# A change to a kernel

A Trainium2 kernel in raw Bass for eight cores. Each change is traced through the code before it is run; then its result is given, and at the end why.

## The inputs

From the reference program:

~~~python
D_MODEL = 1024
BATCH = 8
SEQ = 4096
DEPTH = 1
CHUNK = 64
SUB = 16
N_SUB = CHUNK // SUB
HG_DK = 128
HG_HEADS = D_MODEL // HG_DK
HG_DV = D_MODEL // HG_HEADS
HG_WIDTH = HG_HEADS * HG_DK
HG_VWIDTH = HG_HEADS * HG_DV
CONV_WIDTH = D_MODEL
CONV_TAPS = 31
FFN_HIDDEN = -(-8 * D_MODEL // (3 * 256)) * 256
DEEPNORM_ALPHA = (2 * DEPTH) ** 0.25
DEEPNORM_BETA = (8 * DEPTH) ** -0.25
LN_EPS = 1e-5
IN_WIDTH = 2 * HG_WIDTH + 2 * HG_VWIDTH + 2 * CONV_WIDTH + 2 * D_MODEL
IN_SPLITS = [HG_WIDTH,
             2 * HG_WIDTH,
             2 * HG_WIDTH + HG_VWIDTH,
             2 * HG_WIDTH + 2 * HG_VWIDTH,
             2 * HG_WIDTH + 2 * HG_VWIDTH + CONV_WIDTH,
             2 * HG_WIDTH + 2 * HG_VWIDTH + 2 * CONV_WIDTH,
             2 * HG_WIDTH + 2 * HG_VWIDTH + 2 * CONV_WIDTH + D_MODEL]
kernel_name = "hgrn2_conformer_conv_gated_hybrid"
def setup_inputs(seed: int = 0) -> dict:
    key = jax.random.key(seed)
    ks = jax.random.split(key, 20)
    f32 = jnp.float32
    def nrm(k, shape, scale):
        return jax.random.normal(k, shape, f32) * scale
    return {
        "x": jax.random.normal(ks[0], (BATCH, SEQ, D_MODEL), f32),
        "w_in": nrm(ks[1], (DEPTH, D_MODEL, IN_WIDTH), D_MODEL ** -0.5),
        "lb_param": nrm(ks[2], (DEPTH + 1, HG_WIDTH), 0.1),
        "hg_norm_g": 1.0 + nrm(ks[3], (DEPTH, HG_DV), 0.01),
        "w_hg_out": nrm(ks[4], (DEPTH, HG_VWIDTH, D_MODEL), HG_VWIDTH ** -0.5),
        "conv_w": nrm(ks[5], (DEPTH, CONV_TAPS, CONV_WIDTH), CONV_TAPS ** -0.5),
        "conv_b": nrm(ks[6], (DEPTH, CONV_WIDTH), 0.01),
        "conv_ln_g": 1.0 + nrm(ks[7], (DEPTH, CONV_WIDTH), 0.01),
        "conv_ln_b": nrm(ks[8], (DEPTH, CONV_WIDTH), 0.01),
        "w_conv_out": nrm(ks[9], (DEPTH, CONV_WIDTH, D_MODEL), CONV_WIDTH ** -0.5),
        "w_out": nrm(ks[10], (DEPTH, D_MODEL, D_MODEL), D_MODEL ** -0.5 * DEEPNORM_BETA),
        "ln1_g": 1.0 + nrm(ks[11], (DEPTH, D_MODEL), 0.01),
        "ln1_b": nrm(ks[12], (DEPTH, D_MODEL), 0.01),
        "w_ffn_in": nrm(ks[13], (DEPTH, D_MODEL, 2 * FFN_HIDDEN), D_MODEL ** -0.5),
        "w_ffn_out": nrm(ks[14], (DEPTH, FFN_HIDDEN, D_MODEL), FFN_HIDDEN ** -0.5 * DEEPNORM_BETA),
        "ln2_g": 1.0 + nrm(ks[15], (DEPTH, D_MODEL), 0.01),
        "ln2_b": nrm(ks[16], (DEPTH, D_MODEL), 0.01),
    }
~~~

## The kernel

This version passes the check below. Parts that the changes do not touch are left out, as marked.

~~~python
import numpy as np
from contextlib import ExitStack
import concourse.bass as bass
import concourse.mybir as mybir
from concourse.bass_utils import run_bass_kernel_spmd
F32 = mybir.dt.float32
BF16 = mybir.dt.bfloat16
AF = mybir.ActivationFunctionType
ALU = mybir.AluOpType
D = 1024
NH = 8
FFN = 2816
# ... lines 13 to 19 left out
TS = 512
NT = SEQ // TS
NB = SEQ // 128
NSTEP = 4 * NT
TW = 158
CG = 16
UW = 33
PAGE = 128
NW1 = 12
# ... lines 29 to 35 stand in the diff
         (("P1", 0), ("P3", 2), ("P7", 0), ("P5", 1), ("P2", 0), ("P6", 0), ("P4", 0)) if n >= back]
F1SEQ += [("P3", NPB - 2), ("P5", NPB - 1), ("P3", NPB - 1)]
RAWAT = {"P1": 0, "P2": 1, "P4": 2}
# ... lines 39 to 45 stand in the diff
CSTEPS = NSTEP - 4
def conv_plan():
    units = []
# ... lines 49 to 89 left out
class Sbuf:
# ... lines 91 to 95 left out
    def at(self, name, off, shape, dt):
        nb = 4 if dt == F32 else 2
# ... lines 98 to 104 left out
def build_nc():
    nc = bass.Bass("TRN2", target_bir_lowering=False)
    def din(name, shape):
        return nc.dram_tensor(name, shape, F32, kind="ExternalInput").ap()
# ... lines 109 to 120 left out
    ws_d = nc.dram_tensor("ws", [128, (NWS + KH) * 512], BF16).ap()
    xtb_d = nc.dram_tensor("xtb", [NT, 128, 8, TS], BF16).ap()
# ... lines 123 to 127 left out
    A = Sbuf(nc)
    es = ExitStack()
    with es:
# ... lines 131 to 146 left out
        slots = [A.at(f"W{i}", wo + i * 8192, [128, 8, 512], BF16) for i in range(5)]
        ro = take(65536)
        xT = A.at("xT", ro, [128, NT, 8, TS], BF16)
# ... lines 150 to 176 left out
        def sub(start, end):
            c = [start]
            def f(name, shape, dt):
                nb = 4 if dt == F32 else 2
# ... lines 181 to 191 left out
        lnt = inR("lnt", [128, 4, D], F32)
# ... lines 193 to 226 left out
        def sem(name):
            return es.enter_context(nc.semaphore(name))
        p_f, p_q, p_t, p_a, p_og, p_k, p_o, p_v, p_m = [sem("p_" + n) for n in ("f", "q", "t", "a", "og", "k", "o", "v", "m")]
        p_g, p_c = sem("p_glu"), sem("p_conv")
        a_x0, a_f, a_q, a_og, a_ln, a_sq, a_v, a_e3, a_e2, a_m1, a_m2 = [
            sem("a_" + n) for n in ("x0", "f", "q", "og", "ln", "sq", "v", "e3", "e2", "m1", "m2")]
        a_sg, a_y, a_lb = sem("a_sg"), sem("a_y"), sem("a_lb")
        d_one, d_w8, d_w0, d_w1, d_x1, d_x2, d_cst, d_lb, d_z, d_smk = [
            sem("d_" + n) for n in ("one", "w8", "w0", "w1", "x1", "x2", "cst", "lb", "z", "smk")]
        d_kt, d_am, d_u, d_sc, d_ot, d_qp, d_k3, d_kb, d_q2, d_on = [
            sem("d_" + n) for n in ("kt", "am", "u", "sc", "ot", "qp", "k3", "kb", "q2", "on")]
        d_gu, d_y, d_u0, d_mk = sem("d_glu"), sem("d_y"), sem("d_u0"), sem("d_mask")
        o_e, o_r = sem("o_e"), sem("o_r")
        m_xw = [sem(f"m_xw{k}") for k in range(8)]
        m_s0 = [sem(f"m_s0{k}") for k in range(4)]
        m_s1 = [sem(f"m_s1{k}") for k in range(4)]
        m_sx1 = [sem(f"m_sx1{k}") for k in range(2)]
        m_sx2 = [sem(f"m_sx2{k}") for k in range(2)]
        m_pp, m_id, m_tab, m_lnt = sem("m_pp"), sem("m_id"), sem("m_tab"), sem("m_lnt")
        m_x = {t: sem(f"m_x{t}") for t in range(3, NT)}
        m_w1 = [sem(f"m_w1{k}") for k in range(5)]
        m_T = [sem(f"m_T{k}") for k in range(2)]
        m_y = [sem(f"m_y{k}") for k in range(3)]
        m_os = sem("m_os")
        m_cw = [sem("m_cw0"), sem("m_cw1")]
# ... lines 252 to 261 left out
        SECT = [("ma", 0), ("mb", 0), ("op", 0), ("m", 1), ("f1", 0)]
        for i in range(1, NT):
            SECT += [("op", i), ("f2", i - 1)] + ([("m", i + 1)] if i + 1 < NT else []) + [("f1", i)]
        SECT += [("f2", NT - 1)]
        def branches(what, j):
            return {"ma": (0,), "mb": (1,), "m": (1, 0) if j < 7 else (0, 1)}[what]
        def rows2(i):
            return (2, 3, 0, 1) if i else (0, 1, 2, 3)
        PUSE, PLIST, PBANK, PBEFORE, last_in = {}, [], {}, {}, {}
        emptied_by = {"a": 0, "d": 0}
        NMA = 18
        ring, f1ring = [0], {}
        def plan_bank(key, who, at=None):
            emptied_by[who] += 1
            n = len(PLIST)
            PUSE[key] = (n, who, emptied_by[who])
            PLIST.append(key)
            if n < NMA:
                b = 6 + n % 2
            else:
                b = (ring[0] if at is None else at) % 8
                ring[0] += at is None
            PBANK[key], PBEFORE[key] = b, last_in.get(b)
            last_in[b] = key
        for sc in SECT:
            i = sc[1]
            if sc[0] in ("ma", "mb", "m"):
                for j in range(8):
# ... lines 290 to 296 stand in the diff
                        plan_bank(("ht", i - 1, j - 3), "d")
            elif sc[0] == "op":
                for tb in range(4):
                    for nb in range(2):
                        plan_bank(("op", i, tb, nb), "d")
                    if tb == 0 and i >= 2:
                        plan_bank(("1P3", i - 1, NPB - 1), "d", f1ring[i - 1] + 3)
# ... lines 304 to 312 left out
            elif sc[0] == "f1":
                for jj in range(NFF):
                    plan_bank(("fg", i, jj), "a")
                    plan_bank(("fu", i, jj), "d")
                    if jj == 13 and i + 2 < NT:
                        plan_bank(("c1", i + 2), "a")
                        plan_bank(("c2", i + 2), "d")
            elif i == 0:
                for nb in range(2):
                    for tb in range(4):
                        plan_bank(("f2", i, tb, nb), "d")
            else:
                r = ring[0]
                ring[0] += 8
                for P in WPROD:
                    for q in range(2):
# ... lines 329 to 335 stand in the diff
            return PUSE[key][0] + 1
        def emptied(key):
# ... lines 338 to 345 left out
        WSEQ, WFINAL = [], []
        for sc in SECT:
# ... lines 348 to 357 left out
            elif sc[0] == "f1":
                for n in range(NPB):
                    WSEQ += [(sc, 10 + n), (sc, 200 + n)]
                    P, k = SUMSEQ[4 * n + 3]
                    WFINAL += [("1P4", i, n), ("1" + P, i, k)]
            elif i == 0:
                WSEQ += [(sc, b) for b in range(21, 27)]
                WFINAL += [("f2", i, 3, k // 3) for k in range(6)]
            else:
# ... lines 367 to 377 stand in the diff
        SLAT, MLAT = {}, {}
        for i in range(1, NT):
# ... lines 380 to 387 left out
        SUMROWS = [(22, 3, 8, "P4", 0), (23, 0, 6, "P4", 5)]
        RAWROWS = {"B11": WPROD.index("P1") * KH, "B21": WPROD.index("P2") * KH, "B22": WPROD.index("P3") * KH, "B12": NWS}
        RAWPARTS = {}
        for k in range(2):
            up, low = RAWROWS[("B11", "B12")[k]], RAWROWS[("B21", "B22")[k]]
            RAWPARTS[21 + 3 * k] = [(0, up, 8)]
            RAWPARTS[22 + 3 * k] = [(0, up + 8, 3), (3, low, 5)]
# ... lines 395 to 401 stand in the diff
        a_p2, d_p2 = sem("a_p2"), sem("d_p2")
        LNSEQ = [("l1", 0, tb) for tb in range(4)]
        for i in range(1, NT):
            LNSEQ += [("l1", i, tb) for tb in range(4)] + [("l2", i - 1, tb) for tb in rows2(i - 1)]
# ... lines 406 to 412 stand in the diff
        d_mx, d_st, d_ln, d_cs, d_cn, d_s1, d_s2, d_b = [
            sem("d_" + n) for n in ("mx", "st", "ln", "cs", "cn", "s1", "s2", "b")]
        d_m2, d_r, d_se = sem("d_m2"), sem("d_r"), sem("d_se")
        o_e0, o_pw, o_nb, o_g, o_b, o_s1, o_s2 = [sem("o_" + n) for n in ("e0", "pw", "nb", "g", "b", "s1", "s2")]
        m_on, m_xT2 = sem("m_on"), sem("m_xT2")
        m_R = [sem(f"m_R{k}") for k in range(2)]
        m_cp = [sem(f"m_cp{k}") for k in range(4)]
        m_o = [sem(f"m_o{k}") for k in range(2)]
        def h_of(i):
            return xT2 if i == NT - 1 else hT
        def hidden_done(e, i):
# ... lines 424 to 426 left out
            else:
                e.wait_ge(p_p2, filled(("1P3", i, NPB - 1)))
                e.wait_ge(*emptied(("1P3", i, NPB - 1)))
# ... lines 430 to 432 left out
        def x_here(e, t):
            if t == 0:
                e.wait_ge(a_x0, 8)
            elif t < 3:
                e.wait_ge((d_x1, d_x2)[t - 1], 2)
            else:
                e.wait_ge(m_x[t], 32)
# ... lines 440 to 451 left out
        def tensor_program(e):
# ... lines 453 to 456 left out
            def c_units(units):
                for u in units:
# ... lines 459 to 462 left out
                    if kind == "g":
                        q, blk = divmod(n, NB)
                        W = slots[SLOT1[8 + q]]
# ... lines 466 to 477 left out
                    else:
# ... lines 479 to 483 left out
                        for gr in range(4):
                            for tail in range(2):
                                for j in range(4):
                                    cl, ti = g * CG + gr * 4 + j, (gr * 4 + j) * TW
                                    inst = e.matmul(
                                        ps[32 * j:32 * j + NB, gr * 128:gr * 128 + (30 if tail else 128)],
                                        lhsT=u_[:, cl // 4, (0 if tail else 1):(0 if tail else 1) + NB, cl % 4],
# ... lines 491 to 499 stand in the diff
                    inst.then_inc(p_p2, 1)
            def w_here(n):
                e.wait_ge(*WARRIVE[n])
                return slots[WSLOT[n]]
            def pair_product(i, P, n):
                key, h = ("1" + P, i, n), h_of(i)
                if P in RAWAT:
                    W = quarter(w_here(WIDX[("f1", i), 10 + n]), RAWAT[P])
                else:
                    g = SUMAT[P, n]
                    W = quarter(w_here(WIDX[("f1", i), 200 + g // 4]), g % 4)
# ... lines 511 to 513 left out
                else:
                    m = {"P5": 0, "P6": 1, "P7": 2, "P4": 3}[P]
                    e.wait_ge(d_ht, 4 * (i - 1) + {"P7": 1, "P5": 2, "P6": 3, "P4": 4}[P])
# ... lines 517 to 533 left out
            def conv_sums(i):
                pa, pb = pbank(("c1", i)), pbank(("c2", i))
                e.wait_ge(*before(("c1", i)))
# ... lines 537 to 544 left out
                    e.matmul(pa, lhsT=ones1024[:], rhs=scb[0][:], start=True, stop=True).then_inc(p_p2, 1)
                    e.matmul(pb, lhsT=ones1024[:], rhs=scb[1][:], start=True, stop=True).then_inc(p_p2, 1)
            def tail(s, k):
# ... lines 548 to 554 stand in the diff
            for _ in range(NWARM):
                e.matmul(pst[:, 3584:3712], lhsT=ones128[:], rhs=ones128[:], start=True, stop=True)
            for kc in range(8):
# ... lines 558 to 671 left out
            for sc in SECT[1:]:
                i = sc[1]
                if sc[0] in ("mb", "m"):
                    for j in range(8):
                        n = WIDX[sc, j]
                        W = w_here(n)
# ... lines 678 to 691 stand in the diff
                            conv_sums(1)
                elif sc[0] == "op":
                    e.wait_ge(d_mx, 8 * (i + 1))
                    Ws = [w_here(WIDX[sc, b]) for b in (8, 9)]
                    for tb in range(4):
                        for nb in range(2):
# ... lines 698 to 703 left out
                elif sc[0] == "f1" and i > 0:
                    for tb in range(4):
                        e.wait_ge(*emptied(("ht", i, tb)))
# ... lines 707 to 710 left out
                elif sc[0] == "f1":
                    halves = True
                    for jj in range(NFF):
                        if jj % 2 == 0:
                            W = w_here(WIDX[sc, 10 + jj // 2])
# ... lines 716 to 722 left out
                        for t0, t1 in ((0, 256), (256, 512)) if jj == 0 and halves else ((0, 512),):
                            if jj == 0:
                                for tb in range(t0 // 128, t1 // 128):
                                    e.wait_ge(*emptied(("ht", i, tb)))
# ... lines 727 to 734 left out
                elif i == 0:
                    for nb in range(2):
                        Ws = [w_here(WIDX[sc, 21 + 3 * nb + g]) for g in range(3)]
                        for tb in range(4):
                            key = ("f2", i, tb, nb)
                            e.wait_ge(*before(key))
                            hidden_done(e, 0)
                            chain(pbank(key), [(actb[:, kc, tb * 128:(tb + 1) * 128], Ws[kc // 8][:, kc % 8, :])
                                               for kc in range(NFF)]).then_inc(p_p2, 1)
                else:
                    for m, P in enumerate(WPROD):
                        for g in range(m * KH // 8, ((m + 1) * KH - 1) // 8 + 1):
                            w_here(WIDX[sc, 100 + g])
                        for q in range(2):
                            key = (P, i, q)
                            e.wait_ge(*before(key))
                            if P == "P1":
                                e.wait_ge(d_ml, MLAT["C22", i, KH // 2])
                                e.wait_ge(*emptied(("1P3", i, KH // 2)))
                            elif P in ("P4", "P2"):
                                hidden_done(e, i)
                            else:
                                e.wait_ge(d_sw, 4 * (i - 1) + {"P6": 2, "P7": 3, "P5": 1, "P3": 4}[P])
                            for kc in range(KH):
                                r = m * KH + kc
                                W = slots[WSLOT[WIDX[sc, 100 + r // 8]]]
# ... lines 761 to 771 left out
        def scalar_program(e):
# ... lines 773 to 795 left out
            def conv_mean(i):
                e.wait_ge(p_p2, filled(("c1", i)))
                if i >= 2:
                    e.wait_ge(d_b, 2 * (i - 1))
                e.activation(out=cmean[:], in_=pbank(("c1", i)), func=AF.Copy).then_inc(a_p2, 1)
# ... lines 801 to 810 left out
            def rows_bf16(i, tb):
                n = 4 * i + tb
                e.wait_ge(d_ln, 2 * n + 2)
                if n >= 2:
                    e.wait_ge(p_p2, filled(("ht", (n - 2) // 4, (n - 2) % 4)))
                e.activation(out=hb[n % 2][:], in_=Rb[i % 2][:, tb, :], func=AF.Copy).then_inc(a_hb, 1)
            def copy_bank(P, i, n):
# ... lines 818 to 822 left out
                elif n >= 1:
                    e.wait_ge(d_ml, MLAT["C11" if P == "P1" else "C21", i, n - 1])
# ... lines 825 to 832 left out
            def gate_psum(i, n):
                e.wait_ge(p_p2, filled(("1P3", i, n)))
                if n >= 1:
                    e.wait_ge(*emptied(("1P3", i, n - 1)))
                e.activation(out=gate12[:], in_=pbank(("1P3", i, n))[:, 0:256], func=AF.Silu).then_inc(a_sl, 1)
            def rows_scaled(i, tb):
                r = Rb[i % 2][:, tb, :]
                e.wait_ge(o_nb, L2AT[i, tb] + 1)
                e.activation(out=r, in_=r, func=AF.Identity, scale=stt_[tb][:, 15:16],
                             bias=stt_[tb][:, 16:17]).then_inc(a_ni, 1)
# ... lines 843 to 849 left out
            for kc in range(8):
                e.wait_ge(m_xw[kc], 16)
                e.activation(out=xT[:, 0, kc, :], in_=stg01[:, kc, 0:512], func=AF.Copy).then_inc(a_x0, 1)
# ... lines 853 to 1021 left out
        def vector_program(e):
            def c_units(units):
                for kind, n in units:
# ... lines 1025 to 1039 left out
                    elif n % 2 == 1:
# ... lines 1041 to 1043 left out
                        e.tensor_scalar(out=yst[n % 3][:, :, ::-1], in0=ps.rearrange("p (a b) -> p a b", a=4), scalar1=0.5,
                                        scalar2=None, op0=ALU.mult, op1=ALU.bypass).then_inc(d_y, 1)
            def conv_shift(i, j):
                e.wait_ge(m_cp[j // 2], 16 * (i + 1))
                e.tensor_scalar(out=conv_scratch(i, 0, j), in0=cpre[:, j, :], scalar1=cb[:, j:j + 1], scalar2=None,
                                op0=ALU.add, op1=ALU.bypass).then_inc(d_cs, 1)
            def conv_var(i):
                m2, var = (scr[4], scr[5]) if i else (scr[0], scr[1])
                e.wait_ge(*emptied(("c1", i)))
                e.tensor_tensor(out=m2[:], in0=cmean[:], in1=cmean[:], op=ALU.mult).then_inc(d_m2, 1)
# ... lines 1054 to 1062 left out
            def row_sums(i):
# ... lines 1064 to 1067 left out
                for tb in range(4):
                    e.wait_ge(*emptied(("ht", i, tb)))
# ... lines 1070 to 1074 left out
            def pair_sums(n):
                k = WIDX[("f1", 0), 10 + n]
                W = slots[WSLOT[k]][:].rearrange("p a b -> p (a b)")
# ... lines 1078 to 1089 left out
            def add_bank(P, i, n):
# ... lines 1091 to 1094 left out
                e.tensor_tensor(out=c[:], in0=c[:], in1=pbank(key), op=ALU.add).then_inc(d_p2, 1)
            def hidden_sum(C, i, n):
# ... lines 1097 to 1099 left out
                e.tensor_tensor(out=actb[:, j, t:t + 256], in0=c[:, 0:256], in1=c[:, 256:512], op=ALU.mult).then_inc(d_ml, 1)
            def hidden_psum(i, n):
                e.wait_ge(a_sl, SLAT["C12", i, n])
                e.tensor_tensor(out=actb[:, 2 * n, 256:512], in0=gate12[:], in1=pbank(("1P3", i, n))[:, 256:512],
                                op=ALU.mult).then_inc(d_p2, 1)
            def conv_norm(i, j):
                e.wait_ge(a_c, 2 * i + 2)
                e.wait_ge(a_cq, 8 * i + 8)
                e.scalar_tensor_tensor(out=cpre[:, j, :], in0=cpre[:, j, :], scalar=cb[:, j:j + 1], in1=cmean[:],
                                       op0=ALU.add, op1=ALU.subtract).then_inc(d_cn, 1)
                e.wait_ge(d_cn, 2 * (8 * i + j) + 1)
                e.tensor_tensor(out=cpre[:, j, :], in0=cpre[:, j, :], in1=crstd[:], op=ALU.mult).then_inc(d_cn, 1)
            def row_stats(what, i, tb):
                n, st, R = LNAT[what, i, tb], stt_[tb], Rb[i % 2]
                if (what, i) == ("l2", NT - 1):
                    e.wait_ge(d_se, 4)
                    e.bn_stats(out=st[:, 6:12], in_=R[:, tb, 512:1024]).then_inc(d_st, 2)
                else:
                    for q in range(2):
                        e.bn_stats(out=st[:, q * 6:q * 6 + 6], in_=R[:, tb, q * 512:(q + 1) * 512]).then_inc(d_st, 1)
                e.wait_ge(d_st, 4 * n - 2)
                e.bn_aggr(out=st[:, 12:14], in_=st[:, 0:12]).then_inc(d_st, 1)
                e.wait_ge(d_st, 4 * n - 1)
                e.tensor_scalar(out=st[:, 14:15], in0=st[:, 13:14], scalar1=(4.0 if what == "l1" else 1.0) * LN_EPS,
                                scalar2=None, op0=ALU.add, op1=ALU.bypass).then_inc(d_st, 1)
            def row_norm(i, tb):
                n, st, r = LNAT["l1", i, tb], stt_[tb], Rb[i % 2][:, tb, :]
                e.wait_ge(m_lnt, 16)
                e.scalar_tensor_tensor(out=r, in0=r, scalar=st[:, 12:13], in1=lnt[:, 0, :], op0=ALU.subtract,
                                       op1=ALU.mult).then_inc(d_ln, 1)
                e.wait_ge(d_ln, 2 * (4 * i + tb) + 1)
                e.wait_ge(o_pw, n)
                e.scalar_tensor_tensor(out=r, in0=r, scalar=st[:, 15:16], in1=lnt[:, 1, :], op0=ALU.mult,
                                       op1=ALU.add).then_inc(d_ln, 1)
            def rows_centred(tb):
                r = Rb[1][:, tb, :]
                e.wait_ge(d_st, 4 * LNAT["l2", NT - 1, tb])
                e.scalar_tensor_tensor(out=r, in0=r, scalar=stt_[tb][:, 12:13], in1=lnt[:, 2, :], op0=ALU.subtract,
                                       op1=ALU.mult).then_inc(d_r, 1)
            def rows_spread(tb, c):
                r = Rb[1][:, tb, c]
                e.wait_ge(o_pw, LNAT["l2", NT - 1, tb])
                e.scalar_tensor_tensor(out=r, in0=r, scalar=stt_[tb][:, 15:16], in1=lnt[:, 3, c], op0=ALU.mult,
                                       op1=ALU.add).then_inc(d_r, 1)
# ... lines 1144 to 1155 left out
            def weight_sum(k):
                T3, T1, T2 = Tsum
                if k == 0:
                    for b in range(21, 27):
                        e.wait_ge(*WARRIVE[WIDX[("f2", 0), b]])
# ... lines 1161 to 1171 left out
                else:
                    e.wait_ge(d_tw, 3)
                    e.wait_ge(p_p2, filled(("f2", 0, 3, 0)))
# ... lines 1175 to 1190 left out
            def part_out(P, i, q):
                key, R = (P, i, q), Rb[i % 2]
# ... lines 1193 to 1373 left out
            for sc in SECT[1:]:
                i = sc[1]
                if sc[0] in ("mb", "m"):
                    for j in range(8):
                        order = branches(sc[0], j)
                        terms = []
                        for k, c in enumerate(order):
# ... lines 1381 to 1383 left out
                            e.scalar_tensor_tensor(out=scr[n % 4][:], in0=scr[n % 4][:], scalar=1.0, in1=pbank(("my", i, j, c)),
                                                   op0=ALU.add, op1=ALU.mult).then_inc(d_p2, 1)
# ... lines 1386 to 1391 left out
                        e.tensor_tensor(out=mixed[:, j, :], in0=terms[0], in1=terms[1], op=ALU.add).then_inc(d_mx, 1)
# ... lines 1393 to 1401 left out
                elif sc[0] == "op":
# ... lines 1403 to 1405 left out
                    R = Rb[i % 2]
                    e.wait_ge(m_R[i % 2], 64 * (i // 2 + 1))
                    for tb in range(4):
                        for nb in range(2):
                            key, r = ("op", i, tb, nb), R[:, tb, nb * 512:(nb + 1) * 512]
                            e.wait_ge(p_p2, filled(key))
                            e.scalar_tensor_tensor(out=r, in0=r, scalar=2.0 * ALPHA, in1=pbank(key), op0=ALU.mult,
                                                   op1=ALU.add).then_inc(d_p2, 1)
# ... lines 1414 to 1444 left out
                elif sc[0] == "f1":
                    nxt = i + 2
                    for jj in range(NFF):
                        e.wait_ge(*emptied(("fg", i, jj)))
                        e.wait_ge(p_p2, filled(("fu", i, jj)))
                        e.tensor_tensor(out=actb[:, jj, :], in0=scr[jj % 3][:], in1=pbank(("fu", i, jj)),
                                        op=ALU.mult).then_inc(d_p2, 1)
# ... lines 1452 to 1462 left out
                else:
                    R = Rb[i % 2]
                    if i == 0:
                        weight_sum(0)
                        weight_sum(1)
                        for nb in range(2):
                            for tb in range(4):
                                key, r = ("f2", i, tb, nb), R[:, tb, nb * 512:(nb + 1) * 512]
                                e.wait_ge(p_p2, filled(key))
                                e.wait_ge(d_ln, 2 * tb + 2)
                                e.wait_ge(a_hb, tb + 1)
                                e.scalar_tensor_tensor(out=r, in0=r, scalar=ALPHA, in1=pbank(key), op0=ALU.mult,
# ... lines 1475 to 1484 stand in the diff
                    else:
                        act_sums(i, (0, 1))
                        for P in WPROD:
                            for q in range(2):
                                part_out(P, i, q)
                                if P == "P1" and q == 1:
                                    act_sums(i, (2,))
# ... lines 1492 to 1498 stand in the diff
                                    tb = q + 2 * (P == "P7")
                                    e.wait_ge(*emptied((P, i, q)))
                                    e.bn_stats(out=stt_[tb][:, 0:6], in_=R[:, tb, 0:512]).then_inc(d_se, 1)
                                if P in ("P5", "P3"):
                                    e.wait_ge(*emptied((P, i, q)))
                                    row_stats("l2", i, q + 2 * (P == "P5"))
# ... lines 1505 to 1522 stand in the diff
                    if b in (2, 9):
                        e.wait_ge(d_w0, 4)
# ... lines 1525 to 1540 left out
            def row_shift(i, tb):
                st = stt_[tb]
                e.wait_ge(o_pw, LNAT["l2", i, tb])
                e.tensor_scalar(out=st[:, 16:17], in0=st[:, 12:13], scalar1=st[:, 15:16], scalar2=-1.0, op0=ALU.mult,
                                op1=ALU.mult).then_inc(o_nb, 1)
            def row_scale(i, tb, c):
                n, r = L2AT[i, tb] + 1, Rb[i % 2][:, tb, c]
                e.wait_ge(a_ni, n)
                e.tensor_tensor(out=r, in0=r, in1=lnt[:, 2, c], op=ALU.mult).then_inc(o_g, 1)
            def row_offset(i, tb, c):
                n, r = L2AT[i, tb] + 1, Rb[i % 2][:, tb, c]
                e.wait_ge(o_g, n)
                e.tensor_tensor(out=r, in0=r, in1=lnt[:, 3, c], op=ALU.add).then_inc(o_b, 1)
# ... lines 1554 to 1557 left out
            for s in range(NSTEP):
                t = s % NT
                glus = sum(u[0] == "g" for u in CUNITS[:len(LEAD) + sum(len(h[w]) for h in CPLAN[:s] for w in h)])
                while xq and 4 + 2 * (10 - len(xq)) < glus:
# ... lines 1562 to 1567 left out
                    e.dma_start(out=xT[:, t_, 4 * k:4 * k + 4, :], in_=xt_d[t_, :, 4 * k:4 * k + 4, :]).then_inc(m_x[t_], 16)
                if s >= 1:
                    e.wait_ge(a_f, s + 1)
                    for _ in range(2):
                        if w1q and (s // NT, glus // NB) >= (0, 0) and \
                                s >= {10: 8, 4: 8, 11: 16, 6: 16}.get(w1q[0][0], 0) and \
                                glus >= {3: 32, 5: 64, 7: 96}.get(w1q[0][0], 0):
# ... lines 1575 to 1581 stand in the diff
                            e.dma_start(out=w2b_d[b, :, k * 2048:(k + 1) * 2048],
                                        in_=w2_d[b, :, k * 2048:(k + 1) * 2048]).then_inc(m_cw[b >= 9], 16)
                        else:
                            h = KH * 256
                            to = list(RAWROWS.values())[b - NCAST] * 512 + k * h
                            of = (b - NCAST) * 2 * h + k * h
                            e.dma_start(out=ws_d[:, to:to + h], in_=w2f_d[:, of:of + h]).then_inc(m_cf, 16)
# ... lines 1589 to 1609 left out
                e.tensor_tensor(out=r[:, :, 0:8:2], in0=E[:, :, 0:8:2], in1=E[:, :, 1:8:2], op=ALU.mult).then_inc(o_r, 1)
                cast(1)
            for sc in SECT[2:]:
# ... lines 1613 to 1620 left out
                elif sc[0] == "f2":
                    whole = slice(0, D)
                    if i == NT - 1:
# ... lines 1624 to 1635 stand in the diff
                            row_shift(i, tb)
                            row_scale(i, tb, whole)
                            row_offset(i, tb, whole)
        def sync_program(e):
            def load_w(n):
                sc, b = WSEQ[n]
                if b >= 100:
                    load_parts(n)
                    return
                c0, c1 = (0, 4096)
                if sc[0] == "f1" and sc[1]:
                    c1 = 3072
                elif sc[0] == "ma":
                    c1 = 2048
                elif sc[0] == "mb":
                    c0 = 2048
                if WPRIOR[n] is not None:
                    slot_free(n)
                if b >= 21:
                    e.wait_ge(m_cf, 16 * 8)
                    for at, row, rows in RAWPARTS[b]:
                        e.dma_start(out=slots[WSLOT[n]][:, at:at + rows, :].rearrange("p a b -> p (a b)"),
# ... lines 1658 to 1664 stand in the diff
                if WSEQ[WPRIOR[n]][0] == ("f2", 0):
                    if WSEQ[WPRIOR[n]][1] in (22, 23):
                        e.wait_ge(m_wt, 32)
                    else:
                        e.wait_ge(d_tw, 3)
                if WSEQ[WPRIOR[n]][0] == ("f1", 0):
                    e.wait_ge(d_fs, 4 * (WSEQ[WPRIOR[n]][1] - 9))
            def load_parts(n):
                w = slots[WSLOT[n]][:].rearrange("p a b -> p (a b)")
                slot_free(n)
                if WSEQ[n][1] >= 200:
                    g = WSEQ[n][1] - 200
                    for k in range(2):
                        e.wait_ge(m_fs[k], 64 * (6 - k))
                    e.dma_start(out=w, in_=wf_d[:, g * 4096:(g + 1) * 4096]).then_inc(m_w[WSLOT[n]], 16)
                else:
                    g = WSEQ[n][1] - 100
                    cols = min(8, NWS - 8 * g) * 512
                    e.wait_ge(m_wt, 32)
                    e.wait_ge(m_wu, 48)
                    e.dma_start(out=w[:, 0:cols], in_=ws_d[:, g * 4096:g * 4096 + cols]).then_inc(m_w[WSLOT[n]], 16)
            def store_pair_sums(n):
                for q, P in enumerate(("P5", "P6", "P7", "P3")):
                    if q == 0:
                        e.wait_ge(d_fs, 4 * n + 4)
                    g = SUMAT[P, n]
                    e.dma_start(out=wf_d[:, g * 1024:(g + 1) * 1024], in_=Fst[n % 2][:, q]).then_inc(m_fs[n % 2], 16)
            def store_sums():
                for k, P in enumerate(("P7", "P5", "P6")):
                    r = WPROD.index(P) * KH
# ... lines 1695 to 1697 left out
            def store_in_place():
                e.wait_ge(d_tw, 4)
                for b, a, z, P, r in SUMROWS:
                    r += WPROD.index(P) * KH
                    e.dma_start(out=ws_d[:, r * 512:(r + z - a) * 512],
                                in_=slots[WSLOT[WIDX[("f2", 0), b]]][:, a:z, :].rearrange("p a b -> p (a b)")).then_inc(m_wt, 16)
# ... lines 1704 to 1713 left out
            def load_x(i):
                e.wait_ge(m_xs, 16 * (NT - 1))
                e.dma_start(out=xT2[:], in_=xtb_d[i]).then_inc(m_xT2, 16)
# ... lines 1717 to 1732 left out
            def store_rows(i, tb):
                e.wait_ge(o_b, L2AT[i, tb] + 1)
# ... lines 1735 to 1755 left out
            for s in range(NSTEP + 1):
# ... lines 1757 to 1763 left out
                if s == NSTEP - 4:
                    e.wait_ge(p_g, 4 * NB)
                    load_w(1)
                    e.wait_ge(p_v, NSTEP - 4)
                    load_on(0)
                c_units(CPLAN[s]["f"])
# ... lines 1770 to 1778 stand in the diff
                        load_cpre(0, q)
                for w in ("og", "k", "k2", "v"):
                    c_units(CPLAN[s][w])
                for k in range(3):
                    what, j = TAIL.get((s, k), ("", 0))
                    if what == "m" and j < 6:
                        load_w(j + 2)
                if s == NSTEP - 2:
                    load_w(8)
                    load_w(9)
                if s == NSTEP - 1:
                    load_on(1)
                    e.wait_ge(p_v, NSTEP - 1)
                    for tb in range(4):
# ... lines 1793 to 1800 stand in the diff
                load_cpre(1, q)
            for n0, (sc, b) in enumerate(WSEQ):
# ... lines 1803 to 1805 left out
                if sc[0] == "mb" and b == 4:
# ... lines 1807 to 1812 left out
                if sc == ("op", 0) and b == 8:
                    e.wait_ge(d_mx, 8)
                    e.dma_start(out=lnt[:].rearrange("p a b -> p (a b)"), in_=lnp_d).then_inc(m_lnt, 16)
# ... lines 1816 to 1824 left out
                if sc[0] == "f1":
                    if i == 0:
                        store_pair_sums(b - 10)
                    if b in (11, 13, 15, 17) and 1 <= i < NT - 1:
                        e.wait_ge(m_o[(i - 1) % 2], 64 * ((i - 1) // 2 + 1))
# ... lines 1830 to 1832 left out
                if sc[0] == "op" and b == 8 and 1 <= i < NT - 1:
                    if i == 1:
                        e.wait_ge(m_fs[0], 64 * 6)
                    else:
                        e.wait_ge(p_p2, filled(("1P5", i - 1, NPB - 1)))
# ... lines 1838 to 1845 left out
                if sc[0] == "m" and i >= 2 and i + 1 < NT and b == 1:
                    if i == 2:
                        e.wait_ge(m_wu, 48)
                    else:
                        e.wait_ge(p_p2, filled(("P3", i - 2, 1)))
                    for q in range(4):
                        load_cpre(i + 1, q)
                if sc[0] == "m" and i >= 2 and b in (4, 5, 6, 7):
                    store_rows(i - 2, rows2(i - 2)[b - 4])
# ... lines 1855 to 1867 stand in the diff
            return W[:].rearrange("p a b -> p (a b)")[:, k * 1024:(k + 1) * 1024].rearrange("p (a x c) -> p a x c", a=4, x=2)
        def squares_added(i, n):
# ... lines 1870 to 1872 left out
        def conv_add(e, s1, s2, i, j):
# ... lines 1874 to 1881 left out
            e.tensor_tensor(out=cmean[:], in0=cpre[:, 0, :] if j == 1 else cmean[:], in1=cpre[:, j, :],
                            op=ALU.add).then_inc(s1, 1)
# ... lines 1884 to 1886 left out
            e.tensor_tensor(out=crstd[:], in0=scr[3][:] if j == 1 else crstd[:], in1=scr[3 + j % 3][:],
                            op=ALU.add).then_inc(s2, 1)
# ... lines 1889 to 1924 left out
        w2.append(np.concatenate([h.reshape(8, 128, 256).transpose(1, 0, 2).reshape(128, 2048) for h in halves], axis=1))
    for nb in range(2):
# ... lines 1927 to 1930 left out
        w2.append(np.concatenate([q.transpose(2, 0, 1, 3).reshape(128, 1024) for q in quarters], axis=1))
# ... lines 1932 to 1962 left out
~~~

## The check

Each version is built for the chip and then run in the instruction-level simulator with its race detector on. The run must end, and the outputs must be finite and agree with the reference within bounds. A version can fail by a data race, a semaphore race, a deadlock, NaN or inf, wrong values, a read of memory that it has not written, or a refusal by the build. The simulator fills memory that was never written with NaN and refuses most reads of bytes that still belong to an earlier tile.

## Change 1, to the kernel above

~~~diff
--- before.py
+++ after.py
@@ -29,7 +29,7 @@
 NWARM = 40
 NW2 = 21
 KH = NFF // 2
-WPROD = ("P1", "P4", "P2", "P6", "P7", "P5", "P3")
+WPROD = ("P1", "P4", "P6", "P7", "P5", "P2", "P3")
 NWS = len(WPROD) * KH
 NPB = NFF // 2
 F1SEQ = [(P, n - back) for n in range(NPB) for P, back in
@@ -39,7 +39,7 @@
 SUMSEQ = [k for k in F1SEQ if k[0] not in RAWAT]
 SUMAT = {k: n for n, k in enumerate(SUMSEQ)}
 NCAST = 21
-NCASTS = NCAST + 4
+CASTS_BY = [max(0, min(NCAST, (s - 4) * NCAST // 20)) + max(0, min(4, s - 27)) for s in range(NSTEP + 1)]
 PP_N = 52
 TAB_N = 128 * 1266
 SLOT1 = {0: 0, 1: 1, 8: 4, 2: 2, 9: 3, 3: 4, 4: 0, 10: 1, 5: 3, 6: 2, 11: 4, 7: 1}
@@ -290,7 +290,7 @@
                     for c in branches(sc[0], j):
                         plan_bank(("mg", i, j, c), "a")
                         plan_bank(("my", i, j, c), "d")
-                    if (sc[0], j) in (("ma", 1), ("mb", 6)):
+                    if (sc[0], j) in (("ma", 2), ("mb", 6)):
                         plan_bank(("c1", int(sc[0] == "mb")), "a")
                         plan_bank(("c2", int(sc[0] == "mb")), "d")
                     if sc[0] == "m" and 3 <= j < 7:
@@ -329,7 +329,7 @@
                         plan_bank((P, i, q), "d", r + {"P4": 0, "P2": 2, "P7": 6}.get(P, 4) + q)
                         if i == NT - 2 and P in ("P5", "P3"):
                             tb = q + 2 * (P == "P3")
-                            plan_bank(("ht", NT - 1, tb), "d", r + 2 + q)
+                            plan_bank(("ht", NT - 1, tb), "d", r + (0 if P == "P5" else 2) + q)
         def pbank(key):
             return bank(PBANK[key])
         def filled(key):
@@ -367,11 +367,13 @@
                 WSEQ += [(sc, 100 + g) for g in range((NWS + 7) // 8)]
                 WFINAL += [(WPROD[min(8 * g + 7, NWS - 1) // KH], i, 1) for g in range((NWS + 7) // 8)]
         WIDX = {w: n for n, w in enumerate(WSEQ)}
-        WSLOT = ([0, 4] * 4 + [0, 4, 2, 1] * 2 + [5, 6, 2, 1, 0, 4] * 64)[:len(WSEQ)]
+        WSLOT = ([0, 4] * 4 + [0, 4, 2, 1, 2, 1, 0, 4] + [5, 6, 2, 1, 0, 4] * 64)[:len(WSEQ)]
+        WLOW = (12, 13)
         WPRIOR = [max((k for k in range(8 if 8 <= n < 16 else 0, n) if WSLOT[k] == WSLOT[n]), default=None)
-                  for n in range(len(WSEQ))]
+                  if n not in WLOW else None for n in range(len(WSEQ))]
         m_w = {i: sem(f"m_w{i}") for i in (0, 1, 2, 4, 5, 6)}
         m_wh = {i: sem(f"m_wh{i}") for i in (0, 4)}
+        m_wl = {i: sem(f"m_wl{i}") for i in (2, 1)}
         m_wt, m_wu, m_cf, m_xs = [sem(n) for n in ("m_wt", "m_wu", "m_cf", "m_xs")]
         d_tw, d_sw, d_ht, d_fs, d_ml, a_sl = [sem(n) for n in ("d_tw", "d_sw", "d_ht", "d_fs", "d_ml", "a_sl")]
         m_fs = [sem(f"m_fs{k}") for k in range(2)]
@@ -395,7 +397,7 @@
             RAWPARTS[23 + 3 * k] = [(0, low + 5, 6)]
         WARRIVE, come = {}, {}
         for n in range(len(WSEQ)):
-            way = (m_wh if 8 <= n < 16 and WSLOT[n] in m_wh else m_w)[WSLOT[n]]
+            way = (m_wl if n in WLOW else m_wh if 8 <= n < 16 and WSLOT[n] in m_wh else m_w)[WSLOT[n]]
             come[way.name] = come.get(way.name, 0) + 16 * len(RAWPARTS.get(WSEQ[n][1], (0,)))
             WARRIVE[n] = way, come[way.name]
         p_p2 = sem("p_p2")
@@ -406,7 +408,7 @@
         LNSEQ += [("l2", NT - 1, tb) for tb in rows2(NT - 1)]
         L2AT = {(i, tb): 4 * i + n for i in range(NT) for n, tb in enumerate(rows2(i))}
         LNAT = {k: n + 1 for n, k in enumerate(LNSEQ)}
-        TAIL = {(NSTEP - 3, 0): ("m", 0), (NSTEP - 3, 1): ("m", 1), (NSTEP - 2, 0): ("c", 0), (NSTEP - 2, 1): ("m", 2),
+        TAIL = {(NSTEP - 3, 0): ("m", 0), (NSTEP - 3, 1): ("m", 1), (NSTEP - 2, 0): ("m", 2), (NSTEP - 2, 1): ("c", 0),
                 (NSTEP - 1, 0): ("m", 3), (NSTEP - 1, 1): ("m", 4), (NSTEP, 0): ("m", 5), (NSTEP, 1): ("m", 6),
                 (NSTEP, 2): ("m", 7)}
         a_hb, a_ni, a_cq, a_c, a_un = [sem("a_" + n) for n in ("hb", "ni", "cq", "c", "un")]
@@ -491,9 +493,9 @@
                                         rhs=T[:, ti + 128:ti + 158] if tail else T[:, ti:ti + 128],
                                         start=not tail, stop=bool(tail))
                         inst.then_inc(p_c, 1)
-            def merge_group(i, j, c, W):
+            def merge_group(i, j, c, W, half):
                 x_, o_, u_ = (xT2, on2, un) if i else (xT[:, 0], on0, un)
-                Wh = W[:].rearrange("p a b -> p (a b)")[:, c * 2048:(c + 1) * 2048].rearrange("p (a b) -> p a b", b=256)
+                Wh = W[:].rearrange("p a b -> p (a b)")[:, half * 2048:(half + 1) * 2048].rearrange("p (a b) -> p a b", b=256)
                 for key, cols, src in ((("mg", i, j, c), 0, x_), (("my", i, j, c), 128, (o_, u_)[c])):
                     e.wait_ge(*before(key))
                     inst = chain(pbank(key), [(Wh[:, kc, cols:cols + 128], src[:, kc, :]) for kc in range(8)])
@@ -548,7 +550,7 @@
                 what, j = TAIL.get((s, k), ("", 0))
                 if what == "m":
                     e.wait_ge(m_on, 16)
-                    merge_group(0, j, 0, w_here(WIDX[("ma", 0), j]))
+                    merge_group(0, j, 0, w_here(WIDX[("ma", 0), j]), 0)
                 elif what == "c":
                     conv_sums(0)
             e.wait_ge(d_one, 1)
@@ -678,14 +680,14 @@
                         if sc[0] == "mb":
                             if j == 0:
                                 e.wait_ge(a_un, 8)
-                            merge_group(0, j, 1, W)
+                            merge_group(0, j, 1, W, int(n not in WLOW))
                         else:
                             if j == 0:
                                 e.wait_ge(a_un, 8 * (i + 1))
                                 e.wait_ge(m_xT2, 16 * i)
                                 e.wait_ge(m_on, 16 * (i + 1))
                             for c in branches("m", j):
-                                merge_group(i, j, c, W)
+                                merge_group(i, j, c, W, c)
                             if 3 <= j < 7:
                                 transpose_rows(i - 1, j - 3)
                         if sc[0] == "mb" and j == 6:
@@ -1475,10 +1477,10 @@
                                                        op1=ALU.add).then_inc(d_p2, 1)
                                 if nb == 0 and tb == 0:
                                     weight_sum(2)
-                                if (nb, tb) in ((0, 1), (0, 2), (1, 0), (1, 1)):
-                                    row_norm(1, 2 * nb + tb - (not nb))
                                 if nb == 0 and tb == 3:
                                     weight_sum(3)
+                                if nb == 1:
+                                    row_norm(1, tb)
                                 if nb == 1:
                                     e.wait_ge(*emptied(key))
                                     row_stats("l2", i, tb)
@@ -1492,7 +1494,7 @@
                                 if P == "P4" and q == 1:
                                     act_sums(i, (3,))
                                 if i < NT - 1 and P in ("P2", "P6"):
-                                    row_norm(i + 1, q + 2 * (P == "P6"))
+                                    row_norm(i + 1, q + 2 * (P == "P2"))
                                 if i == NT - 2 and P in ("P5", "P3"):
                                     rows_back(NT - 1, q + 2 * (P == "P3"))
                                 if i == NT - 1 and P in ("P2", "P7"):
@@ -1505,18 +1507,12 @@
                                 if i == NT - 1 and (P, q) == ("P3", 0):
                                     rows_centred(0)
                     if sc == ("f2", NT - 1):
-                        r3 = R[:, 3, :]
                         e.wait_ge(d_r, 1)
                         rows_spread(0, slice(0, D))
                         rows_centred(1)
                         e.wait_ge(d_r, 3)
                         for h in range(2):
                             rows_spread(1, slice(h * 512, h * 512 + 512))
-                        c = slice(512, D)
-                        e.wait_ge(a_ni, L2AT[i, 3] + 1)
-                        e.tensor_tensor(out=r3[:, c], in0=r3[:, c], in1=lnt[:, 2, c], op=ALU.mult).then_inc(d_r, 1)
-                        e.wait_ge(d_r, 6)
-                        e.tensor_tensor(out=r3[:, c], in0=r3[:, c], in1=lnt[:, 3, c], op=ALU.add).then_inc(d_r, 1)
         def gpsimd_program(e):
             def w1_chunk(b, k):
                 if k == 0:
@@ -1575,7 +1571,7 @@
                             w1_chunk(*w1q.pop(0))
                 if s == 1:
                     e.dma_start(out=tabb_d, in_=tab_d).then_inc(m_tab, 16)
-                ca, cz = [max(0, min(NCASTS, (k * NCASTS) // (NSTEP - 11))) for k in (s - 2, s - 1)]
+                ca, cz = [CASTS_BY[s], CASTS_BY[s + 1]]
                 def cast(k):
                     for b in range(ca, cz):
                         if b < NCAST:
@@ -1624,12 +1620,10 @@
                         for tb in (2, 3):
                             row_rstd("l2", i, tb)
                             row_shift(i, tb)
-                        row_scale(i, 2, whole)
+                            row_scale(i, tb, whole)
+                            row_offset(i, tb, whole)
                         row_rstd("l2", i, 0)
                         row_rstd("l2", i, 1)
-                        row_offset(i, 2, whole)
-                        row_scale(i, 3, slice(0, 512))
-                        row_offset(i, 3, slice(0, 512))
                     else:
                         for tb in rows2(i):
                             row_rstd("l2", i, tb)
@@ -1658,7 +1652,8 @@
                                     in_=ws_d[:, row * 512:(row + rows) * 512]).then_inc(m_w[WSLOT[n]], 16)
                     return
                 e.wait_ge(m_cw[b >= 9], 16 * (18 if b < 9 else 24))
-                e.dma_start(out=slots[WSLOT[n]][:].rearrange("p a b -> p (a b)")[:, c0:c1],
+                at = 2048 if n in WLOW else 0
+                e.dma_start(out=slots[WSLOT[n]][:].rearrange("p a b -> p (a b)")[:, c0 - at:c1 - at],
                             in_=w2b_d[b, :, c0:c1]).then_inc(WARRIVE[n][0], 16)
             def slot_free(n):
                 e.wait_ge(p_p2, filled(WFINAL[WPRIOR[n]]))
@@ -1770,9 +1765,9 @@
                 c_units(CPLAN[s]["q"])
                 if s >= 2:
                     store_on(s - 2)
-                if 8 <= s < 7 + NT:
-                    x_here(e, s - 7)
-                    e.dma_start(out=xtb_d[s - 7], in_=xT[:, s - 7]).then_inc(m_xs, 16)
+                if 18 <= s < 17 + NT:
+                    x_here(e, s - 17)
+                    e.dma_start(out=xtb_d[s - 17], in_=xT[:, s - 17]).then_inc(m_xs, 16)
                 if s == NSTEP - 4:
                     e.wait_ge(p_c, 4 * CG)
                     for q in range(4):
@@ -1793,8 +1788,10 @@
                         load_R(0, tb)
                     e.wait_ge(p_q, NSTEP)
                     load_w(10)
+                    load_w(12)
                     e.wait_ge(p_v, NSTEP)
                     load_w(11)
+                    load_w(13)
             store_on(NSTEP - 1)
             for q in range(4):
                 e.wait_ge(a_un, 2 * q + 2)
@@ -1855,13 +1852,13 @@
                 for n in range(n0 + 1, len(WSEQ)):
                     if WPRIOR[n] == n0:
                         load_w(n)
-            for tb, c0, c1, way, n in ((0, 0, D, d_r, 2), (2, 0, D, o_b, L2AT[NT - 1, 2] + 1), (1, 0, 512, d_r, 4),
-                                       (1, 512, D, d_r, 5), (3, 0, 512, o_b, L2AT[NT - 1, 3] + 1), (3, 512, D, d_r, 7)):
+            for tb, c0, c1, way, n in ((2, 0, D, o_b, L2AT[NT - 1, 2] + 1), (3, 0, D, o_b, L2AT[NT - 1, 3] + 1),
+                                       (0, 0, D, d_r, 2), (1, 0, 512, d_r, 4), (1, 512, D, d_r, 5)):
                 row = (NT - 1) * TS + tb * 128
                 e.wait_ge(way, n)
                 e.dma_start(out=out_d[row:row + 128, c0:c1], in_=Rb[1][:, tb, c0:c1]).then_inc(m_o[1], 16)
             for k in range(2):
-                e.wait_ge(m_o[k], 64 * (NT // 2) + 32 * k)
+                e.wait_ge(m_o[k], 64 * (NT // 2) + 16 * k)
         def snap_of(P, n):
             return {"P1": snap[0], "P6": snap[1]}[P] if P != "P7" else snap[2 + n % 2]
         def quarter(W, k):
~~~

### Trace

**1. Hunks, in diff order.**
- `WPROD` becomes P1, P4, P6, P7, P5, P2, P3. It sets the f2 order, rows of `ws_d`, banks and waits.
- `NCASTS` goes and `CASTS_BY` comes.
- The `c1`/`c2` plan moves to `("ma", 2)`.
- The bank of `("ht", NT-1, tb)` becomes r+0+q beside P5 and stays r+2+q beside P3.
- `WSLOT` for n = 8..15 is new, with `WLOW`, `WPRIOR` None for it, and semaphores `m_wl`.
- `WARRIVE` uses `m_wl`. `TAIL` swaps m 2 with c 0.
- `merge_group` takes `half`, at three call sites.
- f2 of i = 0: `row_norm(1, tb)` moves to nb == 1.
- f2 of i ≥ 1: `row_norm(i+1, ·)` now takes rows 0,1 at P6 and rows 2,3 at P2.
- The Vector finish of row 3 goes. Pool does rows 2 and 3 whole.
- `load_w` uses the shift `at`. The `xtb_d` stores move to s = 18..24. `load_w(12)` and `load_w(13)` are added.
- The final stores and the `m_o` total change.

**2. Rows of `ws_d`.** KH = 11 and NWS = 77. P2 moves to row 55, P3 stays at 66 and P4 at 11. `RAWROWS`, `SUMROWS` and `store_sums` all use `WPROD.index`. The matmul uses `r = m * KH + kc` from the same enumeration. The rows agree.

**3. Casts.** `CASTS_BY[24]` is 21, `[27]` is 21, `[31]` and `[32]` are 25. The list has 33 entries, so `[s + 1]` at s = 31 is in range. Each b from 0 to 24 is covered once. Nine w2 casts give `m_cw[0]` = 9·2·16 = 16·18, twelve give 16·24 on the other, and four give `m_cf` = 16·8. The totals are those waited for.

**4. Slots of n = 8..15.** They are 0, 4, 2, 1, 2, 1, 0, 4. n = 10 (mb b = 2) fills columns 2048:4096 of slot 2. n = 12 has c0 = 2048 and `at` = 2048, so it fills 0:2048. The read uses `half = int(n not in WLOW)`, which is 0 for 12 and 1 for 10, so the halves are disjoint. Arrival of 12 is `m_wl[2]` ≥ 16 and is not mixed with `m_w[2]`. `load_w(12)` follows `load_w(10)`'s wait `p_q, NSTEP`. n = 18 in slot 2 has prior 12, which PE uses after 10. n = 14 and 15 have priors 8 and 9. This part closes.

**5. `TAIL` and the bank plan.** The plan now gives ma 0, ma 1, ma 2, then c1/c2. `TAIL` at NSTEP-2 does m 2, then c 0. NMA is still 16 + 2 = 18. The orders match. The scratch used around it is in left out lines.

**6. Are the f2 operands ready in the new order?** P6 waits for `d_sw` offset 2, P7 for 3, P5 for 1, P3 for 4. `act_sums(i, (0, 1))` comes first, (2,) after P1 and (3,) after P4. The counts are reachable in the new order. The buffers that `act_sums` writes are in left out lines.

**7. `row_norm` against `row_stats`, i ≥ 1.** Both use `stt_[tb]`. `LNSEQ` puts l1 of tile i+1 before l2 of tile i, so `stt_[2]` holds the l1 statistics of tile i+1 when f2 of tile i begins.

Take i = 1, with Vector in queue order:
- P6 q 0,1: `row_norm(2, 0)`, `row_norm(2, 1)`.
- P7: no norm.
- P5 q = 0: `row_stats("l2", i, q + 2 * (P == "P5"))` is `row_stats("l2", 1, 2)`. Its `bn_aggr(out=st[:, 12:14], ...)` writes `stt_[2]`.
- P5 q = 1: the same for `stt_[3]`.
- P2 q = 0: `row_norm(i + 1, q + 2 * (P == "P2"))` is `row_norm(2, 2)`. It reads `scalar=st[:, 12:13]`, then `scalar=st[:, 15:16]`.

Before the change, rows 2,3 were normalised at P6, ahead of P5. Now the mean of l1 tile 2 row 2 has been replaced by the mean of l2 tile 1 row 2 when it is read.

**8. Is column 15 ordered?** `row_norm(2, 2)` waits `o_pw, n` with n = `LNAT["l1", 2, 2]`. `LNSEQ` positions: l1 0 takes 1..4, l1 1 5..8, l2 0 9..12, l1 2 13..16, l2 1 17..20. So n = 15. The l2 value for (1, 2) is number 17, since `rows2(1)` starts at 2. It is made by Pool in `row_rstd("l2", 1, 2)`. Readers of `st[:, 15:16]` gate on `o_pw`, so Pool writes that column and raises `o_pw`.

What holds Pool's write 17 until Vector has read for `row_norm(2, 2)`? The body of `row_rstd` is left out. Its input is ready once `row_stats` reaches `d_st` 4·17 = 68, and Vector reaches that at P5 q = 0, ahead of the read in its queue. Formerly that `d_st` value also implied that the read was done, because the Vector queue is strict FIFO. Now it implies nothing about the read. In the other direction `o_pw` ≥ 15 says nothing about write 17. The waits printed between P5 and this read are on `p_p2`, `d_p2` and `d_ln`, none of which carries Pool's write. Pool's write and Vector's read of `stt_[2][:, 15:16]` are unordered. This is a data race, first met in f2 of tile 1.

**9. f2 of i = 0.** At nb = 1, `row_norm(1, tb)` precedes `row_stats("l2", 0, tb)` for the same tb. It reads columns 12 and 15 before `bn_aggr` in the same queue. The order is right here.

**10. Last tile, i = 7.** `row_stats("l2", 7, ·)` begins with `e.wait_ge(d_se, 4)`. The printed increments of `d_se` come at P2 and P7, two each. In the new order P7 brings it to 2, and P5 q = 0 then waits for 4. The other two stand at P2, behind that wait in the same Vector queue. No other increment is printed, so Vector stops for ever. This is a second fault, six tiles later than step 8.

**11. `bn_stats` values at P7.** They need P1, P4, P6 and P7, all earlier in the new order. Only the count in step 10 breaks.

**12. Banks.** P5's `ht` moves to r+0+q, last held by P4. P2 now fills r+2+q later, and P3's `ht` follows it there. `plan_bank` and `before` follow the same loop order. These close.

**13. End of kernel.** Pool's `o_b` reaches 29 for row 2 and 30 for row 3, which match `L2AT + 1`. Five final stores give 80 on `m_o[1]`; with 192 before, the total is 272 = 64·4 + 16. `d_r` waits of 2, 4 and 5 match one centring, one spread, one centring and two spreads. These close.

**14. Stores of `xtb_d`.** s = 18..24 stores tiles 1..7, seven increments, and `load_x` waits for 16·7. No printed line conflicts.

**15. Weighing.** Two faults stem from the new `WPROD` order. From tile 1 on, the statistics columns of rows 2 and 3 are reused before `row_norm` of the next tile reads them. Pool's write of column 15 races with Vector's read there, and the mean is wrong as well. At tile 7 the `d_se` wait blocks. The run meets the race first, well before the deadlock, and wrong values would show only at the end. The forecast is a data race on `stt_[2]` in f2 of tile 1. The remaining doubt is whether the stop on `d_se` is what gets reported.

Verdict before the run: it fails with a data race (chance of passing: 2 in 100).

### Result

The version failed with a data race.

~~~text
RaceCondition: Single-core race (core 0)
WRITE(sb_st2_85_127) without proper synchronization with prior op READ(sb_st2_85_127) which is Pool instruction #307, but this WRITE is only synchronized with Pool instructions through #306.
Prior Instruction I-30884 :  PL TensorTensor out=[dt.float32@sb_st2_85_127_set+15:[[64, 128], [1, 1]]] in=[dt.float32@sb_st2_85_127_set+14:[[64, 128], [1, 1]], dt.float32@sb_pp_2_44_set+51:[[52, 128], [1, 1]]] op=AluOpType.pow  update:S[o_pw]++1
Current Instruction I-27509 : DVE TensorScalarPtr out=[dt.float32@sb_st2_85_127_set+14:[[64, 128], [1, 1]]] in=[dt.float32@sb_st2_85_127_set+13:[[64, 128], [1, 1]], 0.00001] op0=AluOpType.add reverse0=False op1=AluOpType.bypass reverse1=False apply_transpose=False is_tensor_scalar_addr=False is_scalar_tensor_tensor=False is_tensor_tensor_scan=False negate_second_output=False  update:S[d_st]++1
~~~

## Trying a fix

The message names column 14 of `sb_st2`, not step 8's column 15, but the reuse in steps 7 and 8 causes it. Pool #307, the `pow`, reads the variance of `("l1", i + 1, 2)`; the DVE add in `row_stats("l2", i, 2)` overwrites it, ordered only through #306. Formerly `row_norm(i + 1, 2)` ran first and its `e.wait_ge(o_pw, n)` supplied the order. The new `WPROD` together with `q + 2 * (P == "P2")` puts that wait after P5. The norms of rows 2 and 3 must precede P5: P7 is the last such place, keeps the `d_ln` order and orders columns 12, 14 and 15 together. Step 10's `d_se` slip has the same source: rows 2 and 3 need count 2, rows 0 and 1 count 4.

~~~diff
--- before.py
+++ after.py
@@ -1115,5 +1115,5 @@
                 n, st, R = LNAT[what, i, tb], stt_[tb], Rb[i % 2]
                 if (what, i) == ("l2", NT - 1):
-                    e.wait_ge(d_se, 4)
+                    e.wait_ge(d_se, 2 if tb >= 2 else 4)
                     e.bn_stats(out=st[:, 6:12], in_=R[:, tb, 512:1024]).then_inc(d_st, 2)
                 else:
@@ -1494,6 +1494,6 @@
                                 if P == "P4" and q == 1:
                                     act_sums(i, (3,))
-                                if i < NT - 1 and P in ("P2", "P6"):
-                                    row_norm(i + 1, q + 2 * (P == "P2"))
+                                if i < NT - 1 and P in ("P6", "P7"):
+                                    row_norm(i + 1, q + 2 * (P == "P7"))
                                 if i == NT - 2 and P in ("P5", "P3"):
                                     rows_back(NT - 1, q + 2 * (P == "P3"))
~~~

Each `row_norm` now waits for the `pow` and reads its columns before `row_stats` reuses them, with the `d_ln` counts still rising in row order 0 to 3. In tile 7, P7 brings `d_se` to 2 before P5, and P2 brings it to 4 before P3, so nothing blocks there. The remaining risk is a fault that the race hid: P2 now reads its operand later, and the buffers of `act_sums` and the waits of the next f1 are left out. That leaves a pass likely, not sure. Chance of passing: 77 in 100.

The patched version passed the check.

The pass confirms both edits together. Neither was run alone, nor was the patched version run on a chip. It is a cure: `WPROD` stays, and rows 2 and 3 lose only their norm's place at P2. Two claims are too strong. The norms need not "precede P5", nor is P7 "the last such place": the loop prints `row_norm` ahead of `row_stats`, so P5 would do. Rows 2 and 0 need `d_se` counts of only 1 and 3.

## Why change 1 failed

The rule is that a write needs an ordering after another engine's earlier read. The race detector asks for it; before the change, the `o_pw` wait in `row_norm`, ahead of `row_stats` in Vector's queue, gave it.

A second rule covers `d_se`: an engine must not wait for counts that it raises only later in its own queue.

A chip would be harmed: `bn_aggr` replaces the mean in column 12 before `row_norm` reads it, whatever Pool's timing.

The trace in hindsight. The forecast was right, decided by step 7, which found `row_stats` ahead of `row_norm` on `stt_[2]`. Step 8 took a later pair than the one reported.

Step 8 is false in "The waits printed between P5 and this read are on `p_p2`, `d_p2` and `d_ln`": `row_stats` also waits on `d_st`, and `row_norm` on `m_lnt` and `o_pw`.

Step 10's `d_se` stop holds in the code but no run showed it. The patched version ran to its end with that wait changed as well. Steps 5, 6, 8 and 11 lean on left-out lines.

To carry over. When a reordered loop moves a consumer of per-row scratch past the next producer on the same scratch, check which wait told the producer's engine that the other engine had finished reading, and whether that wait now comes too late.
